# A change to a kernel

A Trainium2 kernel in raw Bass. Each change is traced through the code before it is run; then its result is given, and at the end why.

## The inputs

From the reference program:

~~~python
D_MODEL = 1024
BATCH = 1
SEQ = 256
DEPTH = 2
REL_BUCKETS = 32
REL_MAX_EXACT = 16
REL_MAX_DIST = 128
ATTN_HEADS = 8
GLA_HEADS = 4
GLA_DK = 64
GLA_DV = 128
GLA_RANK = 16
GLA_TAU = 16.0
GLA_CHUNK = 64
SWA_HEADS = ATTN_HEADS
SWA_KV_HEADS = 2
SWA_DH = 64
SWA_WINDOW = 128
MOBA_HEADS = ATTN_HEADS
MOBA_KV_HEADS = 2
MOBA_DH = 128
MOBA_BLOCK = 256
MOBA_TOPK = 3
MOBA_Q_CHUNK = 32
EPS = 1e-6
A_WIDTH = GLA_HEADS * GLA_DV
B_WIDTH = SWA_HEADS * SWA_DH
C_WIDTH = MOBA_HEADS * MOBA_DH
EVEN_WIDTH = A_WIDTH + B_WIDTH
EVEN_SPLITS = (GLA_HEADS * GLA_DK, GLA_HEADS * GLA_DK, A_WIDTH, GLA_RANK, A_WIDTH,
               B_WIDTH, SWA_KV_HEADS * SWA_DH, SWA_KV_HEADS * SWA_DH, B_WIDTH)
EVEN_COLS = 2832
ODD_SPLITS = (C_WIDTH, MOBA_KV_HEADS * MOBA_DH, MOBA_KV_HEADS * MOBA_DH, C_WIDTH)
ODD_COLS = 2560
N_EVEN = (DEPTH + 1) // 2
N_ODD = DEPTH // 2
PLE_DIM = 256
N_EVEN_2 = (DEPTH + 1) // 2
N_ODD_2 = DEPTH // 2
DA_HEADS = 4
DA_HEAD_DIM = 64
ROPE_THETA = 500000.0
def setup_inputs(seed=0):
    out = dict(first_inputs(seed))
    for name, value in second_inputs(seed + 1).items():
        if name != "x":
            out[name + "_2"] = value
    for name, value in third_inputs(seed + 2).items():
        if name != "x":
            out[name + "_3"] = value
    return out
def setup_inputs(seed=0):
    import zlib
    import numpy as np
    out = dict(_drawn_inputs(seed))
    spreads = {}
    factors = {'c_ln_b_2': 2.748,
     'attn_norm_g_3': 2.7,
     'mla_q_norm_g_3': 8.0,
     'mla_kv_norm_g_3': 8.0,
     'ffn_norm_g_3': 4.087,
     'final_norm_g_3': 2.979}
    for name, (base, spread) in spreads.items():
        noise = np.random.default_rng([zlib.crc32(name.encode()), seed]).standard_normal(out[name].shape)
        drawn = base * np.exp(spread * noise) if base else spread * noise
        out[name] = jnp.asarray(drawn.astype(out[name].dtype))
    for name, factor in factors.items():
        out[name] = (out[name] * factor).astype(out[name].dtype)
    return out
~~~

## The kernel

This version passes the check below. Parts that the changes do not touch are left out, as marked.

~~~python
import concourse.bass as bass
from concourse import mybir
F32 = mybir.dt.float32
F32R = mybir.dt.float32r
I32 = mybir.dt.int32
U32 = mybir.dt.uint32
ALU = mybir.AluOpType
ACT = mybir.ActivationFunctionType
AX_X = mybir.AxisListType.X
ENG = mybir.EngineType
ds = bass.ds
P = 128
D = 1024
KT = D // P
SEQ = 256
NT = SEQ // P
# ... lines 17 to 25 left out
NEXP = 8
TOPK3 = 64
NEG = -1.0e30
SLOTS = 128
# ... lines 30 to 44 left out
    for name, width in fields:
        table[name] = (at, width)
        at += width
    return table, at
# ... lines 49 to 55 stand in the diff
    ("final2", 8))
ROWS, N_ROWS = layout(("gla", P), ("subln", P), ("sinks", 8), ("lambda", 256), ("freq", 8))
WIDE_ROWS = ("final1", "lng", "lnb", "final2", "final3")
class Prog:
# ... lines 60 to 66 left out
        other.chunk, other.again = self.chunk, AHEAD + MOE_CHUNKS
        return other
    def tell(self, ins, sem):
        ins.then_inc(sem, 1)
        self.sent[sem.num] = self.sent.get(sem.num, 0) + 1
    def told(self, sem):
        return sem, self.sent[sem.num]
    def next(self, sem, by=1):
        self.passed[sem.num] = self.passed.get(sem.num, 0) + by
        return sem, self.passed[sem.num]
    def step(self, ins):
        self.tell(ins, self.own)
    def join(self):
        self.e.wait_ge(*self.told(self.own))
def last_layer(X):
    return 1 + NEXP + (NEXP if X.again else 0)
class Flow:
    def __init__(self, nc, name):
        def sem(what):
            return nc.alloc_semaphore(f"{name}_{what}")
        self.landed = [[sem(f"landed{k}_{half}") for half in range(2)] for k in range(RING)]
        self.high_made, self.split, self.used = sem("high_made"), sem("split"), sem("used")
        self.silu, self.acted, self.act_turned = sem("silu"), sem("acted"), sem("act_turned")
        self.act_high, self.act_low = sem("act_high"), sem("act_low")
        self.chosen, self.product, self.part_high, self.part_low = (
            sem("chosen"), sem("product_made"), sem("part_high"), sem("part_low"))
        self.weighted, self.w_turned, self.gates_made, self.spread_made, self.kept = (
# ... lines 94 to 108 stand in the diff
        def buf(name, shape, dtype=F32):
            return nc.alloc_sbuf_tensor(name, shape, dtype)
        self.ring = buf("ring", [P, RING, CHUNK])
        self.high = buf("high", [P, RING, CHUNK], F32R)
        self.low = buf("low", [P, RING, CHUNK], F32R)
# ... lines 114 to 121 left out
        self.mix = buf("mix", [P, NT, D])
        work_at = nc.sbuf_base
        self.work = buf("work", [P, WORK])
        self.spread = nc.alloc_sbuf_tensor_at("spread", [P, NEXP, SEQ], F32R, offset=work_at + 4 * SPREAD)
        self.logit = buf("logit", [P, 2, NT, KEYS3])
        self.probT = buf("probT", [P, 2, NT * NT, P])
        self.probM = buf("probM", [META, 2, NT, P])
        self.small = buf("small", [P, 256])
        self.both_gains = self.small[:, 224:240]
# ... lines 131 to 139 stand in the diff
        at, width = CONSTS[name]
        return self.consts[0:rows, at:at + width]
    def col(self, name, k):
# ... lines 143 to 157 left out
    def tokens(self, lo, width):
# ... lines 159 to 163 left out
def stream_part(k, flow, first, last, offset):
    sp, stream = k.nc.sync, k.a["stream"]
    def load(n, turn):
        for half in range(2):
            if type(turn) is not int or n >= RING:
                sp.wait_ge(flow.split, turn * (2 * RING) + (2 * (n - RING) + half + 1))
            cols = slice(half * HALF, (half + 1) * HALF)
            sp.dma_start(k.ring[:, n % RING, cols], stream[turn * RING + (n + offset), :, cols]).then_inc(
# ... lines 172 to 178 left out
        with k.nc.Fori(0, turns, engines=(ENG.SP,)) as r:
# ... lines 180 to 184 left out
def split_high(A, k, flow, c, i=0, halves=(0, 1)):
    slot = c % RING
    for half in halves:
# ... lines 188 to 191 left out
        A.e.copy(k.high[:, slot, cols], k.ring[:, slot, cols]).then_inc(flow.high_made, 1)
def split_low(V, k, flow, c, i=0, halves=(0, 1)):
    slot = c % RING
    for half in halves:
        cols = slice(half * HALF, (half + 1) * HALF)
        V.e.wait_ge(flow.high_made, i * (2 * RING) + (2 * c + half + 1))
        V.e.tensor_tensor(k.low[:, slot, cols], k.ring[:, slot, cols], k.high[:, slot, cols].bitcast(F32),
                          ALU.subtract).then_inc(flow.split, 1)
def wait_split(T, flow, c, i=0):
    T.e.wait_ge(flow.split, i * (2 * RING) + (2 * c + 2))
# ... lines 202 to 205 left out
    T.e.matmul(out, x[0], w[0], start=start, stop=False, **more)
    T.e.matmul(out, x[0], w[1], start=False, stop=False, **more)
    return T.e.matmul(out, x[1], w[0], start=False, stop=stop, **more)
def split_high_next(A, k, c, halves=(0, 1)):
    if c < k.n_chunks + A.again:
        split_high(A, k, k.main, c, 0, halves)
def split_low_next(V, k, c, halves=(0, 1)):
# ... lines 213 to 217 left out
def turn_pe(T, k, src, tiles, k_tiles, freed="parts_low", at=0):
# ... lines 219 to 223 left out
        for n, kt in enumerate(ks):
# ... lines 225 to 236 left out
def turn_act(A, k, tiles, k_tiles, high, gain=None, at=0, k0=0):
    width = sum(tiles)
    for b, ks in enumerate(turn_banks(tiles, k_tiles)):
        A.e.wait_ge(*A.next(k.s["turned"]))
        for n, kt in enumerate(ks):
# ... lines 242 to 245 left out
def turn_dve(V, k, tiles, k_tiles, dst, gain=None, at=0, k0=0):
    width = sum(tiles)
    high, low = dst
    for b, ks in enumerate(turn_banks(tiles, k_tiles)):
        V.e.wait_ge(*V.next(k.s["parts_high"]))
        for n, kt in enumerate(ks):
# ... lines 252 to 255 left out
def parts_made(T, k):
    T.e.wait_ge(k.s["parts_low"], T.passed[k.s["parts_low"].num])
def preload(A, k, func):
    A.e.activation(k.small[0:1, 218:219], k.small[0:1, 216:217], func)
def newton(V, k, out, var, scratch, done=None):
    V.e.wait_ge(*V.next(k.s["root"]))
# ... lines 262 to 284 left out
        kt = 2 * b + n
        ins = T.e.transpose(k.ps[:, 4 + b, (n * NT + t) * P:(n * NT + t + 1) * P], k.h[:, t, kt * P:(kt + 1) * P],
                            k.const("ident"))
    return ins
def turn_pair(T, k, b, turned="turned"):
    turn_columns(T, k, b, 0)
    T.tell(turn_columns(T, k, b, 1), k.s[turned])
def turn_first(T, k, turned="turned"):
    turn_pair(T, k, 0, turned)
    turn_pair(T, k, 1, turned)
def turn_last(T, k, t, turned="turned"):
    for b in (2, 3):
        ins = turn_columns(T, k, b, t)
# ... lines 298 to 300 left out
    turn_dve(V, k, TWO, 4, k.xT, gain, at=4)
def turn_last_dve(V, k, gain):
    turn_dve(V, k, TWO, 4, tuple(part[:, 4:8, :] for part in k.xT), gain, at=6, k0=4)
def first_products(T, k, sem, bank):
    c = T.chunk
    high, low = k.xT
    parts = k.s["parts_low"]
    def products(t, kts):
        for kt in kts:
# ... lines 310 to 336 left out
def first_pairs_pe(T, k, tiles):
    c = T.chunk
    high, low = k.xT
# ... lines 340 to 353 left out
        for kt in range(KT):
# ... lines 355 to 361 left out
        ins = A.e.activation(k.work[:, SCR + t * 512:SCR + (t + 1) * 512], k.h[:, t, cols], ACT.Square,
                             accum_out=squares_of(k, 0)[:, 2 * half + t:2 * half + t + 1])
    return ins
def root_act(A, k, out):
    A.e.wait_ge(*A.next(k.s["var_made"]))
    A.tell(A.e.activation(out, var_of(k), ACT.Sqrt), k.s["root"])
def roots_act(A, k, twice):
    if twice:
        A.e.wait_ge(*A.next(k.s["gained"]))
# ... lines 371 to 376 left out
def deferred_act(A, k, gain, sem, first, last, twice=False, start=False):
    turn_act(A, k, TWO, 4, k.xT[0], gain, at=4)
    if start:
        split_high(A, k, k.main, A.chunk)
    A.e.wait_ge(sem, A.passed.get(sem.num, 0) + first)
# ... lines 382 to 384 left out
    if start:
        A.e.wait_ge(k.s["x_last"], 16)
    else:
        A.e.wait_ge(*A.next(sem, last))
# ... lines 389 to 393 left out
def scaled(A, k):
    A.e.wait_ge(*A.next(k.s["scaled"]))
def mean_dve(V, k):
    ss, var = squares_of(k, 0), var_of(k)
    V.e.wait_ge(*V.next(k.s["squared"]))
    V.step(V.e.tensor_tensor(var, ss[:, 0:2], ss[:, 2:4], ALU.add))
    V.join()
    V.tell(V.e.tensor_scalar(var, var, 1.0 / D, 1e-6, ALU.mult, ALU.add), k.s["var_made"])
# ... lines 402 to 406 left out
def scale_twice_dve(V, k):
    gained, r1, r = gained_of(k), first_scale_of(k), scale_of(k)
    V.e.wait_ge(*V.next(k.s["final_loaded"], 16))
    for t in range(NT):
        ins = V.e.tensor_tensor(gained[:, t, :], k.h[:, t, :], k.wide[:, 0, :], ALU.mult)
# ... lines 412 to 415 left out
    V.e.wait_ge(*V.next(k.s["squared"]))
# ... lines 417 to 420 left out
    V.tell(V.e.tensor_scalar(var, var, 1.0 / D, 1e-6, ALU.mult, ALU.add), k.s["var_made"])
    newton(V, k, r, var, tmp)
    V.join()
    V.tell(V.e.tensor_tensor(r, r, r1, ALU.mult), k.s["scaled"])
    V.e.wait_ge(*V.told(k.s["gained"]))
    for t in range(NT):
        V.step(V.e.tensor_scalar(k.h[:, t, :], gained[:, t, :], r1[:, t:t + 1], None, ALU.mult))
def load_row_act(A, k, name):
    at = WIDE_ROWS.index(name)
    A.e.dma_start(k.wide[:, 0, :], k.a["wide_rows"][:, at * D:(at + 1) * D].to_broadcast([P, D])).then_inc(
# ... lines 431 to 433 left out
def meta_square_act(A, k):
    A.e.wait_ge(k.s["spatial_loaded"], 64)
    A.tell(A.e.activation(k.work[0:META, 6144 + D:6144 + 2 * D], meta_of(k), ACT.Square,
                          accum_out=k.small[0:META, 52:53]), k.s["squared"])
def meta_var_dve(V, k):
    V.e.wait_ge(*V.next(k.s["squared"]))
    V.tell(V.e.tensor_scalar(k.small[0:META, 53:54], k.small[0:META, 52:53], 1.0 / D, 1e-6, ALU.mult, ALU.add),
           k.s["var_made"])
def meta_root_act(A, k):
    A.e.wait_ge(*A.next(k.s["var_made"]))
# ... lines 444 to 448 left out
    V.tell(V.e.tensor_scalar(meta_of(k), meta_of(k), r, None, ALU.mult), k.s["normed"])
def meta_pe(T, k):
    T.e.wait_ge(*T.next(k.s["normed"]))
    for kt in range(KT):
        ins = T.e.transpose(k.ps[:, 7, kt * META:(kt + 1) * META], meta_of(k)[:, kt * P:(kt + 1) * P],
                            k.const("ident", META)[:, 0:META])
    T.tell(ins, k.s["meta_turned"])
def meta_parts_dve(V, k):
    scaled_rows = k.work[:, 6144 + D:6144 + D + KT * META].rearrange("p (k m) -> p k m", k=KT)
    high, low = (part[:, :, SEQ:KEYS3] for part in k.xT)
    V.e.wait_ge(*V.next(k.s["meta_turned"]))
# ... lines 460 to 464 left out
    V.tell(V.e.tensor_tensor(low, scaled_rows, high.bitcast(F32), ALU.subtract), k.s["meta_parts"])
def gated_pe(T, k, flow, x, c0, u, y, between):
    ps = k.ps
    high, low = (part[:, 0:512].rearrange("p (f s) -> p f s", f=2) for part in k.smallT)
    act = k.area(SWI, 2, NT, P)
    ident = k.const("ident")
    def up(f, c, i=0, turned=None):
        wait_split(T, flow, c, i)
        for kt in range(KT):
# ... lines 474 to 477 left out
    def turn(f, i):
        T.e.wait_ge(flow.acted, i * 2 + (22 * u + f + 1))
        ins = T.e.transpose(ps[:, 6 + f, 0:P], act[:, f, 0, :], ident)
# ... lines 481 to 483 left out
        for half in range(2):
# ... lines 485 to 487 left out
    def turn_round(i, start=False):
        turn(0, i)
        up(0, c0 + 2, i, 1)
        wait_split(T, flow, c0 + 3, i)
        down(0, c0 + 3, i, start)
        down(1, c0 + 3, i, start).then_inc(flow.used, 1)
        up(1, c0 + 4, i)
# ... lines 495 to 500 stand in the diff
    turn(0, FG - 1)
    turn(1, FG - 1)
    between(1)
# ... lines 504 to 506 left out
def gated_act(A, k, flow, c0, u, split, between):
    ps, n = k.ps, P
    silu = k.area(SWI + 512, 2, NT, P)
    high = k.smallT[0][:, 0:512].rearrange("p (f s) -> p f s", f=2)
    hidden = ps[:, 4:6, :].rearrange("p f (t m w) -> p f t m w", t=NT, m=2)
    def activate(f, c, i, more):
        A.e.wait_ge(flow.used, i * RING + (c + 1))
        if type(more) is not int or u:
            A.e.wait_ge(flow.acted, more * 2 + (22 * u + f - 1))
        A.e.activation(silu[:, f, 0, :], hidden[:, f, 0, 0, :], ACT.Silu).then_inc(flow.silu, 1)
    def parts(f, i):
        A.e.wait_ge(flow.act_turned, i * 2 + (22 * u + f + 1))
        A.e.copy(high[:, f, 0:n], ps[:, 6 + f, 0:n]).then_inc(flow.act_high, 1)
# ... lines 520 to 536 left out
def gated_dve(V, k, flow, c0, u, split, between):
    ps, n = k.ps, P
    act, silu = k.area(SWI, 2, NT, P), k.area(SWI + 512, 2, NT, P)
    high, low = (part[:, 0:512].rearrange("p (f s) -> p f s", f=2) for part in k.smallT)
# ... lines 541 to 545 left out
    def parts(f, i):
        V.e.wait_ge(flow.act_high, i * 2 + (22 * u + f + 1))
        V.e.tensor_tensor(low[:, f, 0:n], ps[:, 6 + f, 0:n], high[:, f, 0:n].bitcast(F32), ALU.subtract).then_inc(
            flow.act_low, 1)
    split(V, k, flow, c0 + AHEAD)
    activate(0, 0)
# ... lines 552 to 557 stand in the diff
        parts(1, i)
        activate(0, i + 1)
        split(V, k, flow, c0 + 3 + AHEAD, i)
        split(V, k, flow, c0 + 4 + AHEAD, i)
# ... lines 562 to 571 left out
def dense_pe(T, k, u):
    high, low = k.xT
    flow, c0 = k.main, T.chunk
    acts = hidden_of(k)[2]
    sem, parts = k.s["added"], k.s["parts_low"]
    def products(f, c, m, kts):
        for kt in kts:
# ... lines 579 to 582 left out
    def first():
        T.e.wait_ge(flow.split, 2 * c0 + 1)
        T.e.wait_ge(sem, T.passed[sem.num] - 1)
# ... lines 586 to 588 left out
        T.e.wait_ge(sem, T.passed[sem.num])
# ... lines 590 to 597 left out
    def up(f, c, i=0):
# ... lines 599 to 602 left out
    def sums(f, t, half, c, start=False, stop=False):
# ... lines 604 to 621 left out
        return sums(1, t, half, c, stop=True)
# ... lines 623 to 625 left out
    T.e.wait_ge(*T.next(k.s["diagonal"]))
    for t in range(NT):
        ins = T.e.matmul(k.ps[:, 6, t * P:(t + 1) * P], k.const("tril")[:, P - 1:P].to_broadcast([P, P]),
                         scale_rows(k)[1][:, t, :], start=True, stop=True)
# ... lines 630 to 640 left out
    T.e.wait_ge(*T.next(k.s["ffn_added"], 2))
# ... lines 642 to 647 left out
def skip_split(A, k, flow, c, i=0):
    if type(i) is not int or c < k.n_chunks + A.again:
        split_high(A, k, flow, c, i)
def skip_split_low(V, k, flow, c, i=0):
    if type(i) is not int or c < k.n_chunks + V.again:
        split_low(V, k, flow, c, i)
def dense_act(A, k, u):
    flow, c0 = k.main, A.chunk
    places, sums, (high, low) = hidden_of(k)
# ... lines 657 to 659 left out
    def parts(f, i):
        A.e.wait_ge(flow.acted, i * 2 + (22 * u + f + 1))
        A.e.wait_ge(flow.used, i * RING + (c0 + 1))
        A.e.copy(high[:, f, :], places[:, f, :]).then_inc(flow.act_high, 1)
# ... lines 664 to 680 left out
def dense_dve(V, k, u):
    flow, c0 = k.main, V.chunk
    places, sums, (high, low) = hidden_of(k)
    spread, diagonal = scale_rows(k)
    def scale(f, i, c):
        V.e.wait_ge(flow.used, i * RING + c + 1)
        V.e.tensor_tensor(places[:, f, :], sums[:, f, 0, :], spread, ALU.mult).then_inc(flow.act_turned, 1)
# ... lines 688 to 690 left out
    def parts(f, i):
        V.e.wait_ge(flow.act_high, i * 2 + (22 * u + f + 1))
        V.e.tensor_tensor(low[:, f, :], places[:, f, :], high[:, f, :].bitcast(F32), ALU.subtract).then_inc(
            flow.act_low, 1)
    V.e.wait_ge(*V.told(k.s["scaled"]))
    for t in range(NT):
        ins = V.e.tensor_scalar(diagonal[:, t, :], k.const("ident"), scale_of(k)[:, t:t + 1], None, ALU.mult)
# ... lines 698 to 775 left out
def jobs_act(A, k, jobs, banks, part):
    for n in part:
        turned = A.next(k.s["heads_turned"])
# ... lines 779 to 781 left out
def jobs_dve(V, k, jobs, banks, part):
    for n in part:
        turned = V.next(k.s["heads_turned"])
        if n % 2 == 0:
            V.e.wait_ge(*turned)
            V.tell(V.e.tensor_copy(*job_copy(k, banks, n, jobs[n])), k.s["heads_v"])
# ... lines 788 to 790 left out
class Steps:
# ... lines 792 to 808 left out
    def got(self, k, h):
        bank, at = self.outs[h % 2]
        return k.ps[:, bank, at:at + NT * self.dv]
def step_pe(T, k, a, s):
    ident = k.const("ident")
# ... lines 814 to 821 left out
    if h >= 0:
# ... lines 823 to 826 left out
        for t in range(NT):
            out = a.got(k, h)[:, t * a.dv:(t + 1) * a.dv]
            last = len(a.blocks) - NT + t
            for b in range(last + 1):
                if a.blocks[b][1] == P:
                    left, n = k.probT[:, h % 2, n, :], n + 1
                else:
                    left = k.probM[:, h % 2, t, :]
# ... lines 835 to 837 left out
    if 0 <= h < a.heads:
        bank, at = a.prob[h % 2]
# ... lines 840 to 861 left out
        ins = A.e.activation(L, L, ACT.Exp, bias=nmax[:, s, t:t + 1], accum_out=total[:, s, t:t + 1])
    if a.sink is not None:
        ins = A.e.activation(extra[:, s, :], nmax[:, s, :], ACT.Exp, bias=a.sink(s))
    A.tell(ins, k.s["soft"])
def spread_act(A, k, a, s):
# ... lines 867 to 869 left out
    bank, at = a.prob[h % 2]
# ... lines 871 to 873 left out
    ins = A.e.copy(k.probT[:, h % 2, 0:3, :].rearrange("p b w -> p (b w)"), k.ps[:, bank, at:at + 3 * P])
    if a.meta:
        ins = A.e.copy(k.probM[:, h % 2, :, :].rearrange("p b w -> p (b w)"), a.meta_rows(k))
# ... lines 877 to 890 left out
        ins = V.e.tensor_reduce(nmax[:, s, t:t + 1], a.logits_of(k, s, t), AX_X, ALU.max, negate=True)
# ... lines 892 to 896 left out
        ins = V.e.tensor_scalar(nmax[:, s, :], extra[:, s, :], -1.0, None, ALU.mult)
# ... lines 898 to 913 left out
    ins = V.e.tensor_tensor(a.out(h), got, total[:, h, :].unsqueeze(2).to_broadcast([P, NT, a.dv]), ALU.mult)
# ... lines 915 to 917 left out
        ins = V.e.tensor_tensor(a.out(h), a.out(h), a.gate(h), ALU.mult)
# ... lines 919 to 951 left out
        ins = T.e.matmul(k.ps[0:8, 6 + kind, 0:BIAS], k.small[0:33, 192:200], bucket[:, kind, 0:BIAS],
                         start=True, stop=True)
# ... lines 954 to 974 left out
def chunk_pe(T, k, m, tiles, after=None):
    c = T.chunk
    high, low = k.xT
# ... lines 978 to 984 left out
        for kt in range(KT):
# ... lines 986 to 992 left out
def evac_act(A, k, dst, m, func=None, at=None, r=None):
# ... lines 994 to 997 left out
        ins = A.e.activation(dst[:, :, at:at + CW], got, func or ACT.Copy)
# ... lines 999 to 1003 left out
def half_pe(T, k, n, part):
    c, t, bank = T.chunk, n % NT, n % 3
    high, low = k.xT
# ... lines 1007 to 1010 left out
    for kt in range(2 * part, 2 * part + 2):
        at = 4 * (n // 4) + kt
        x = tuple(half[:, at, t * P:(t + 1) * P] for half in k.xT)
        ins = times(T, k.ps[:, bank, :], x, weights(k, c, kt * 512, 512), kt == 0, kt == 3)
# ... lines 1015 to 1027 left out
    V.tell(V.e.tensor_tensor(k.h[:, t, cols], k.h[:, t, cols], k.ps[:, n % 3, :], ALU.add), k.s["added"])
def last_halves_pe(T, k, router=False):
    added = k.s["added"]
# ... lines 1031 to 1062 left out
    V.tell(V.e.tensor_scalar(ss, ss, 1.0 / P, 1e-6, ALU.mult, ALU.add), k.s["var_made"])
# ... lines 1064 to 1079 left out
        self.up, self.downT = k.work[0:16, 4608:4864], k.work[0:16, 4864:5120]
# ... lines 1081 to 1115 left out
    for kt in range(KT):
        w = tuple(part[:, kt, :] for part in g.down_parts)
        ins = times(T, k.ps[0:16, 2, 0:SEQ], w, (k.xT[0][:, kt, 0:SEQ], k.xT[1][:, kt, 0:SEQ]), kt == 0, kt == KT - 1)
# ... lines 1119 to 1122 left out
        ins = T.e.matmul(k.ps[:, 3, t * 256:(t + 1) * 256], g.downT[:, t * P:(t + 1) * P], g.up, start=True, stop=True)
# ... lines 1124 to 1208 left out
    turn_pe(T, k, k.mix_tile, TWO, 4, at=1)
# ... lines 1210 to 1230 left out
    evac_act(A, k, g.pr, 0, r=r)
# ... lines 1232 to 1238 left out
    A.step(A.e.activation(g.t1, g.t1, ACT.Exp, scale=-1.0))
    A.join()
    A.tell(A.e.activation(g.t1, g.t1, ACT.Ln, bias=1.0), s["logged"])
    evac_act(A, k, g.pr, 1, r=r)
# ... lines 1243 to 1245 left out
    evac_act(A, k, g.pr, 2, r=r)
# ... lines 1247 to 1249 left out
    A.e.activation(g.t2, g.b, ACT.Exp, scale=-1.0)
# ... lines 1251 to 1575 left out
def weight_dve(V, k):
    lam = k.row("lambda").rearrange("p (a b d) -> p a b d", a=2, b=2)
    prod = k.wide[:, 1, 0:128].rearrange("p (a d) -> p a d", a=2)
# ... lines 1579 to 1779 left out
def ple_gate_pe(T, k, m):
    c = T.chunk
    high, low = k.xT
# ... lines 1783 to 1816 left out
def ple_act(A, k, gain, twice=False):
# ... lines 1818 to 1843 left out
    added = A.passed.get(k.s["prod_out"].num, 0)
# ... lines 1845 to 1969 left out
def spatial_dve(V, k):
# ... lines 1971 to 1982 left out
    V.e.wait_ge(k.s["spatial_loaded"], 64)
    V.e.wait_ge(*V.told(k.s["centred"]))
# ... lines 1985 to 1987 left out
    V.e.wait_ge(*V.next(k.s["var_sq"]))
# ... lines 1989 to 2000 left out
    def groups(pair):
        V.e.wait_ge(*V.next(k.s["gated_mm"]))
# ... lines 2003 to 2030 left out
class Route:
    def __init__(self, k):
        at = [MOE]
        def area(*shape):
            v = k.area(at[0], *shape)
            at[0] += shape[0] * (shape[1] if len(shape) == 2 else 1)
            return v
        self.rw, self.lg, self.top = area(KT, 8), area(NT, 8), area(NT, 8)
        self.idx, self.idf = area(NT, 8).bitcast(U32), area(NT, 8)
        self.gates, self.place, self.place2, self.chosen = area(NT, 8), area(NT, 9), area(NT, 9), area(NT, 8)
        self.pick, self.most, self.ones = area(NT, 8), area(2), area(P)
        self.more = self.most[:, 1:2].bitcast(I32)
        self.xs = k.proj[:, 0:KT * SEQ].rearrange("p (k s) -> p k s", k=KT)
def router_operand_act(A, k, half):
    xs = Route(k).xs
    A.e.wait_ge(k.s["heads_turned"], A.next(k.s["heads_turned"], 2)[1] - 1)
# ... lines 2047 to 2051 left out
def router_operand_dve(V, k, half):
    xs = Route(k).xs
    V.e.wait_ge(*V.next(k.s["heads_turned"], 2))
# ... lines 2055 to 2059 left out
def route_pe(T, k):
# ... lines 2061 to 2067 left out
    T.e.wait_ge(s["added"], T.passed[s["added"].num] - 1)
    turn_last(T, k, 0, "heads_turned")
    T.e.wait_ge(*T.next(s["router_loaded"], 16))
    T.e.wait_ge(*T.next(s["xs_act"]))
    T.e.wait_ge(*T.next(s["xs_dve"]))
    scores(range(4))
    T.e.wait_ge(s["added"], T.passed[s["added"].num])
    turn_last(T, k, 1, "heads_turned")
    T.e.wait_ge(*T.next(s["xs_act"]))
    T.e.wait_ge(*T.next(s["xs_dve"]))
    T.tell(scores(range(4, 8)), s["route_made"])
    T.e.wait_ge(*T.next(s["chosen_made"]))
# ... lines 2080 to 2085 left out
    T.e.wait_ge(*T.next(s["normed"]))
def route_act(A, k):
    r, s = Route(k), k.s
    A.e.dma_start(r.rw, k.a["router_w_2"][0].rearrange("(k p) e -> p k e", p=P)).then_inc(s["router_loaded"], 16)
    router_operand_act(A, k, 0)
    A.e.wait_ge(s["added"], A.passed[s["added"].num] + 6)
# ... lines 2092 to 2094 left out
    A.e.wait_ge(*A.next(s["added"], 8))
    A.join()
    A.tell(square_act(A, k, 1), s["squared"])
    root_act(A, k, scale_of(k))
    preload(A, k, ACT.Exp)
    scaled(A, k)
    for t in range(NT):
        ins = A.e.activation(k.mix[:, t, :], k.h[:, t, :], ACT.Copy, scale=scale_of(k)[:, t:t + 1])
# ... lines 2103 to 2108 stand in the diff
    scale_h_dve(V, k)
    V.e.wait_ge(*V.next(s["route_made"]))
    V.step(V.e.tensor_copy(r.lg, ps[:, 3, 0:16].rearrange("p (t e) -> p t e", t=NT)))
# ... lines 2112 to 2133 left out
    V.e.wait_ge(*V.next(s["expd"]))
# ... lines 2135 to 2145 left out
    V.e.wait_ge(*V.next(s["counted"]))
# ... lines 2147 to 2149 left out
    V.step(V.e.tensor_scalar(r.more, r.most[:, 0:1], 0.5, None, ALU.is_gt))
    V.step(V.e.tensor_scalar(r.place, r.place, 1.0, None, ALU.subtract))
    V.join()
    V.tell(V.e.tensor_scalar(r.place2, r.place, float(SLOTS), None, ALU.subtract), s["routed"])
class Moe:
# ... lines 2155 to 2160 stand in the diff
    def out(self, e):
        return self.outs[:, e * D:(e + 1) * D]
    def rows(self, e):
        return self.out(e).rearrange("p (n w) -> p n w", n=KT)
def slot_tokens(k, u):
    return tuple(part[:, :, u * SLOTS:(u + 1) * SLOTS] for part in k.xT)
# ... lines 2167 to 2172 left out
def moe_pe(T, k, flow, c0, u0, read=None):
    m, ps, kept = Moe(k), k.ps, (NEXP - 1 if T.again else 0)
    def gather(bank, n):
        for kt in range(4 * n, 4 * n + 4):
            for t in range(NT):
                ins = T.e.matmul(ps[:, bank, (kt % 4) * P:(kt % 4 + 1) * P], k.mix[:, t, kt * P:(kt + 1) * P],
                                 m.sel[:, t, :], start=(t == 0), stop=(t == NT - 1))
        T.tell(ins, flow.product)
    def turn_weighted(n):
        T.e.wait_ge(*T.next(flow.weighted))
        if n:
            T.e.wait_ge(*T.next(flow.spread_made))
        for g in range(8):
# ... lines 2186 to 2194 stand in the diff
        more = read()
    for e in range(NEXP):
        u = e % 2
        T.e.wait_ge(*T.next(flow.part_low, 2))
        if e >= 2:
            T.e.wait_ge(flow.kept, kept + e - 1)
# ... lines 2201 to 2212 stand in the diff
    T.e.wait_ge(*T.next(flow.spread_made))
    for e in range(NEXP):
        T.e.wait_ge(*T.next(flow.part_low))
# ... lines 2216 to 2226 left out
def moe_act(A, k, flow, c0, u0, read=None):
    m, ps, more = Moe(k), k.ps, None
    def high(u, bank, n):
        A.e.wait_ge(*A.next(flow.product))
        for kt in range(4 * n, 4 * n + 4):
            ins = A.e.activation(slot_tokens(k, u)[0][:, kt, :], ps[:, bank, (kt % 4) * P:(kt % 4 + 1) * P], ACT.Copy,
                                 scale=k.col("ffn1", kt))
        A.tell(ins, flow.part_high)
    def gates(n):
        A.e.wait_ge(*A.next(flow.w_turned))
        for e in range(4):
            ins = A.e.activation(k.work[:, SCR + e * SEQ:SCR + (e + 1) * SEQ],
                                 ps[:, e // 2, e % 2 * SEQ:(e % 2 + 1) * SEQ], ACT.Copy,
                                 accum_out=m.gate[:, 4 * n + e:4 * n + e + 1])
        if n:
            A.join()
# ... lines 2243 to 2253 stand in the diff
            gates(n)
            if n == 0:
                A.e.wait_ge(*A.told(flow.gates_made))
                rows(0, m.rows(0))
        gated_act(A, k, flow, c0 + e * FFN_CHUNKS, u0 + e, split_high, between)
        if e < NEXP - 1:
            A.e.wait_ge(flow.used, c0 + (e + 1) * FFN_CHUNKS)
            A.tell(A.e.copy(m.out(e), ps[:, 2 * u:2 * u + 2, :].rearrange("p b w -> p (b w)")), flow.kept)
        if e == 0 and read is not None:
            A.e.wait_ge(*A.next(k.s["routed"]))
            more = read()
    A.e.wait_ge(flow.used, c0 + MOE_CHUNKS - 1)
    A.e.wait_ge(*A.told(flow.gates_made))
    for e in range(1, NEXP):
        if e >= 2:
            A.e.wait_ge(*A.next(flow.product))
        if e == NEXP - 1:
            A.e.wait_ge(flow.used, c0 + MOE_CHUNKS)
        rows(e, m.rows(e) if e < NEXP - 1 else out_sums(k, e))
# ... lines 2273 to 2279 stand in the diff
        V.tell(ins, flow.chosen)
    def weigh(n):
        for e in range(4 * n, 4 * n + 4):
            for t in range(NT):
                ins = V.e.tensor_scalar(m.weighted[:, e * NT + t, :], m.slots, place[:, t, e:e + 1],
                                        gates[:, t, e:e + 1], ALU.is_equal, ALU.mult)
        V.tell(ins, flow.weighted)
    def spread(n):
# ... lines 2288 to 2292 left out
    def low(u, bank, n):
        V.e.wait_ge(*V.next(flow.part_high))
        for kt in range(4 * n, 4 * n + 4):
            ins = V.e.scalar_tensor_tensor(slot_tokens(k, u)[1][:, kt, :], ps[:, bank, (kt % 4) * P:(kt % 4 + 1) * P],
                                           k.col("ffn1", kt), slot_tokens(k, u)[0][:, kt, :].bitcast(F32),
                                           ALU.mult, ALU.subtract)
        V.tell(ins, flow.part_low)
    def rows(e, src):
        high, low_part = out_parts(k, e)
# ... lines 2302 to 2317 stand in the diff
            if (e, n) == (NEXP - 2, 1):
                weigh(0)
            if (e, n) == (NEXP - 1, 0):
                weigh(1)
                rows(0, m.rows(0))
        gated_dve(V, k, flow, c0 + e * FFN_CHUNKS, u0 + e, split_low, between)
        if e == 0 and read is not None:
            V.e.wait_ge(*V.told(k.s["routed"]))
            more = read()
    for e in range(1, NEXP):
        rows(e, m.rows(e) if e < NEXP - 1 else out_sums(k, e))
    return more
def moe_add_dve(V, k, turn):
# ... lines 2331 to 2337 stand in the diff
    return k.nc.values_load(Route(k).more[0:1, 0:1], engines=(engine,), min_val=0, max_val=1)
def moe_again_pe(T, k):
    T.e.wait_ge(*T.next(k.main.moe_added, 4))
    ident = k.const("ident")
    T.e.transpose(k.ps[:, 4, 0:P], ident, ident).then_inc(k.main.used, AHEAD)
# ... lines 2343 to 2345 left out
def moe_again_act(A, k):
    A.e.wait_ge(*A.next(k.main.moe_added, 4))
# ... lines 2348 to 2361 left out
def after_experts_pe(T, k):
    T.e.wait_ge(*T.next(k.main.moe_added, 2))
# ... lines 2364 to 2378 left out
def block2_pe(T, k):
# ... lines 2380 to 2384 left out
    more = moe_pe(T, k, k.main, T.chunk, 1, lambda: overflow(k, ENG.PE))
    T.chunk += MOE_CHUNKS
    return more
def block2_act(A, k):
# ... lines 2389 to 2397 left out
    more = moe_act(A, k, k.main, A.chunk, 1, lambda: overflow(k, ENG.Activation))
    A.chunk += MOE_CHUNKS
    return more
def block2_dve(V, k):
# ... lines 2402 to 2416 left out
    more = moe_dve(V, k, k.main, V.chunk, 1, r.gates, r.place, lambda: overflow(k, ENG.DVE))
# ... lines 2418 to 2466 left out
JOB_BANKS, INDEX_BANKS, MLA_BANKS, DSA_BANKS = (3, 4, 5), (6, 7), (3, 4, 5), (3, 4)
# ... lines 2468 to 2515 left out
def choose_dve(V, k, b3, s):
# ... lines 2517 to 2521 left out
    if s < 8:
# ... lines 2523 to 2525 left out
        for t in range(NT):
            left = b3.left[:, at[t]:at[t] + b3.keys[t]]
# ... lines 2528 to 2594 left out
def block3_pe(T, k):
# ... lines 2596 to 2610 left out
    index = Jobs(T, k, b3.index_jobs, INDEX_BANKS)
# ... lines 2612 to 2671 left out
def block3_act(A, k):
# ... lines 2673 to 2711 left out
    A.e.wait_ge(*A.next(k.s["kr_turned"]))
# ... lines 2713 to 2760 left out
    A.e.wait_ge(*A.next(k.s["ffn_added"], 2))
    A.step(square_act(A, k, 0))
    preload(A, k, ACT.Sqrt)
    A.e.wait_ge(*A.next(k.s["ffn_added"], 2))
# ... lines 2765 to 2768 left out
    gained = gained_of(k)
# ... lines 2770 to 2772 left out
    A.e.dma_start(out[:, 1, :], k.h[:, 1, :]).then_inc(k.s["out_stored"], 16)
def block3_dve(V, k):
# ... lines 2775 to 2795 left out
    V.e.wait_ge(*V.next(k.s["ki_turned"]))
# ... lines 2797 to 2799 left out
    V.e.wait_ge(*V.next(k.s["small_out"], 8))
# ... lines 2801 to 2835 left out
    gained = gained_of(k)
    V.e.wait_ge(*V.next(k.s["final_loaded"], 16))
    for half in range(2):
        cols = slice(half * 512, (half + 1) * 512)
        for t in range(NT):
            dense_out_dve(V, k, t, half)
        V.e.wait_ge(*V.told(k.s["ffn_added"]))
        for t in range(NT):
            V.step(V.e.tensor_tensor(gained[:, t, cols], k.h[:, t, cols], k.wide[:, 0, cols], ALU.mult))
# ... lines 2845 to 2850 stand in the diff
    evac = N_IN1 + N_ODD + N_IN2 + N_OUT + N_CIN + N_OUT
    meta = b3.prm.unsqueeze(1)
    G.e.wait_ge(k.s["evac"], evac + 1)
    rope3(G, k, b3.pr[:, :, 160:224], 1, 32, 0, scratch)
# ... lines 2855 to 2873 left out
def tensor_program(k):
    T = Prog(k.nc.tensor, None)
    block1_pe(T, k)
    more = block2_pe(T, k)
# ... lines 2878 to 2885 left out
def scalar_program(k):
# ... lines 2887 to 2889 left out
    more = block2_act(A, k)
# ... lines 2891 to 2898 left out
def vector_program(k):
# ... lines 2900 to 2902 left out
    more = block2_dve(V, k)
# ... lines 2904 to 2908 left out
        moe_again_dve(over, k)
        after_experts_dve(over, k)
        block3_dve(over, k)
# ... lines 2912 to 2917 stand in the diff
    sp, part = k.nc.sync, k.moe_at + MOE_CHUNKS + AHEAD
    set_up_sync(k)
    stream_part(k, k.main, 0, part, 0)
    sp.wait_ge(k.s["routed"], 1)
    more = overflow(k, ENG.SP)
# ... lines 2923 to 2928 left out
def store_rows_sync(k):
    k.nc.sync.wait_ge(k.s["final_done"], 1)
# ... lines 2931 to 2939 left out
def shape_constants():
    import math
    import numpy as np
    i = np.arange(P)
    k = np.zeros((P, N_CONST), np.float32)
    def put(name, value):
# ... lines 2946 to 2951 stand in the diff
    put("half", i[:, None] // 64 == np.arange(2)[None, :])
    put("tril", i[:, None] <= i[None, :])
    q = i[:, None, None] + P * np.arange(NT)[None, :, None]
    seen = np.where(np.arange(SEQ)[None, None, :] <= q, 0.0, NEG)
    put("causal", np.concatenate([seen[:, 0, 0:P], seen[:, 1, :]], axis=1))
# ... lines 2957 to 2978 left out
def weight_stream(w):
# ... lines 2980 to 3010 left out
    def mixed(a):
        return np.concatenate([a[:, 0:1536], a[:, 2048:3072], a[:, 1536:2048]], axis=1)
    def third(a, ukv, uq):
        first = np.concatenate([a[:, 256:416], a[:, 2464:2536], np.zeros((D, 24), a.dtype), a[:, 0:256]], axis=1)
# ... lines 3015 to 3033 left out
def small_arrays(w):
    import numpy as np
    cols = np.zeros((P, N_COLS), np.float32)
    def put(name, a, width):
        at = COLS[name][0]
        cols[:, at:at + width] = a.reshape(width, P).T
# ... lines 3040 to 3081 left out
~~~

## The check

Each version is built for the chip and then run in the instruction-level simulator with its race detector on. The run must end, and the outputs must be finite and agree with the reference within bounds. A version can fail by a data race, a semaphore race, a deadlock, NaN or inf, wrong values, a read of memory that it has not written, or a refusal by the build. The simulator fills memory that was never written with NaN and refuses most reads of bytes that still belong to an earlier tile.

## Change 1, to the kernel above

~~~diff
--- before.py
+++ after.py
@@ -49,7 +49,7 @@
 CONSTS, N_CONST = layout(
     ("ident", P), ("tri", P), ("same", P), ("half", 2), ("tril", P), ("causal", P + SEQ),
     ("causal3", P + META + KEYS3), ("cos16", 48), ("sin16", 48), ("cos32", 96), ("sin32", 96), ("experts", NEXP),
-    ("upto", P), ("slots", SLOTS))
+    ("upto", P), ("slots", SLOTS), ("tokens", NT))
 COLS, N_COLS = layout(
     ("norm0", 8), ("norm1", 8), ("mix0", 8), ("mix1", 8), ("ffn0", 8), ("ffn1", 8), ("ple0", 8), ("ple1", 8),
     ("attn3", 8), ("ffn3", 8), ("q3", 2), ("kv3", 1), ("conv", 12), ("bs", 8), ("final1", 8),
@@ -94,15 +94,16 @@
             sem("weighted"), sem("weighted_turned"), sem("gates_made"), sem("spread_made"), sem("expert_kept"))
         self.moe_added = sem("moe_added")
 SIGNALS = (
-    "added angled angles_made bias_loaded bias_made centred chosen_made cleared conv_high conv_low conv_made "
-    "conv_z copied counted diagonal diff down_high down_loaded down_made down_ready down_split ends evac expd "
-    "exped exps ffn_added ffn_made final_done final_loaded gained gated gated_mm gla_done gla_made gla_scored "
-    "half_made heads_a heads_turned heads_v idx_added idx_made index_roped kd_made ke_made kept ki_copied "
-    "ki_turned kr_copied kr_turned kv_added left line_stored logged masked masked_l meta_parts meta_turned mixed "
-    "mla_roped normed ones_set out_stored outed p_loaded params parts_high parts_low plain pool_roped "
-    "probs_turned prod prod_out qk_roped reduced relu_made root route_made routed router_loaded rows_stored0 "
-    "rows_stored1 scale_spread scaled scored small_made small_out soft spatial_done spatial_loaded spread squared "
-    "states summed topped turned var_made var_sq weighed wsn_ready x_first x_last xs_act xs_dve z_made z_scaled").split()
+    "added all_chosen angled angles_made bias_loaded bias_made centred chosen_made cleared conv_high conv_low "
+    "conv_made conv_z copied counted diagonal diff down_high down_loaded down_made down_ready down_split ends "
+    "evac expd exped exps ffn_added ffn_made final_done final_loaded gained gated gated_mm gla_done gla_made "
+    "gla_scored half_made heads_a heads_turned heads_v idx_added idx_made index_roped indices_made kd_made "
+    "ke_made kept ki_copied ki_turned kr_copied kr_turned kv_added left line_stored logged masked masked_l "
+    "meta_parts meta_turned mixed mla_roped normed ones_set out_stored outed p_loaded params parts_high parts_low "
+    "plain pool_roped probs_turned prod prod_out qk_roped reduced relu_made root route_made routed router_loaded "
+    "rows_stored0 rows_stored1 scale_spread scaled scored small_made small_out soft spatial_done spatial_loaded "
+    "spread squared states summed tokens_stored topped turned var_made var_sq weighed wsn_ready x_first x_last "
+    "xs_act xs_dve z_made z_scaled").split()
 class Kernel:
     def __init__(self, nc, args, out):
         self.nc, self.a, self.out = nc, args, out
@@ -131,9 +132,11 @@
         self.ps = nc.alloc_psum_tensor("ps", [P, 8, 512], F32)
         self.bias_line = nc.dram_tensor("bias_line", [2, 8 * BIAS], F32).ap()
         self.bias_rows = nc.dram_tensor("bias_rows", [P, 2 * 8 * BIAS], F32).ap()
+        self.token_rows = nc.dram_tensor("token_rows", [SEQ, D], F32).ap()
         self.n_chunks = args["stream"].shape[0]
         self.moe_at = N_IN1 + 2 * N_OUT + N_ODD + N_IN2 + FFN_CHUNKS + 3 * N_OUT + 1 + N_CIN
         self.main = Flow(nc, "chunk")
+        self.rows_gathered = [nc.alloc_semaphore(f"rows_gathered{u}") for u in range(2)]
         self.s = {name: nc.alloc_semaphore(name) for name in SIGNALS}
         self.steps = {x: nc.alloc_semaphore(f"{x}_steps") for x in ("act", "dve", "pool")}
     def const(self, name, rows=P):
@@ -495,6 +498,7 @@
     up(0, c0)
     between(0)
     up(1, c0 + 1)
+    between(2)
     turn_round(0, True)
     with k.nc.Fori(1, FG - 1, engines=(ENG.PE,)) as i:
         turn_round(i)
@@ -552,6 +556,7 @@
     between(0)
     split(V, k, flow, c0 + 1 + AHEAD)
     activate(1, 0)
+    between(2)
     with k.nc.Fori(0, FG - 1, engines=(ENG.DVE,)) as i:
         parts(0, i)
         split(V, k, flow, c0 + 2 + AHEAD, i)
@@ -2103,6 +2108,8 @@
     A.tell(ins, s["normed"])
     A.e.wait_ge(*A.next(s["diff"]))
     A.tell(A.e.activation(k.small[:, 212:214], k.small[:, 210:212], ACT.Exp), s["expd"])
+    A.e.wait_ge(*A.told(s["expd"]))
+    A.e.dma_start(k.token_rows.rearrange("(t p) d -> p t d", p=P), k.mix[:, :, :]).then_inc(s["tokens_stored"], 16)
 def route_dve(V, k):
     r, ps, s, sm = Route(k), k.ps, k.s, k.small
     experts = k.const("experts")
@@ -2155,6 +2162,8 @@
     def __init__(self, k):
         self.sel, self.spread = k.area(1024, NT, P), k.spread
         self.weighted = k.area(4096, NEXP * NT, P)
+        self.chosen = self.weighted
+        self.index = k.small[:, 192:200].bitcast(U32)
         self.gate = k.small[:, 56:64]
         self.outs = k.proj[:, 0:NEXP * D]
         self.slots = k.const("slots")
@@ -2186,9 +2195,29 @@
             ins = T.e.transpose(ps[:, g // 4, (g % 4) * P:(g % 4 + 1) * P], m.weighted[:, 8 * n + g, :],
                                 k.const("ident"))
         T.tell(ins, flow.w_turned)
-    T.e.wait_ge(*T.next(flow.chosen))
-    gather(2, 0)
-    gather(3, 1)
+    def indices(first):
+        T.e.wait_ge(*T.next(k.s["all_chosen"]))
+        for e in range(first, NEXP):
+            for t in range(NT):
+                ins = T.e.matmul(ps[:, 3, e:e + 1], m.chosen[:, e * NT + t, :], k.const("tokens")[:, t:t + 1],
+                                 start=(t == 0), stop=(t == NT - 1))
+        T.tell(ins, flow.product)
+    def turn_rows(e, bank, n):
+        if n == 0:
+            sem = k.rows_gathered[e % 2]
+            T.e.wait_ge(*T.next(sem, 16))
+        for kt in range(4 * n, 4 * n + 4):
+            ins = T.e.transpose(ps[:, bank, (kt % 4) * P:(kt % 4 + 1) * P], k.mix[:, e % 2, kt * P:(kt + 1) * P],
+                                k.const("ident"))
+        T.tell(ins, flow.product)
+    if T.again:
+        indices(0)
+        turn_rows(0, 2, 0)
+        turn_rows(0, 3, 1)
+    else:
+        T.e.wait_ge(*T.next(flow.chosen))
+        gather(2, 0)
+        gather(3, 1)
     more = None
     if read is not None:
         T.e.wait_ge(*T.next(k.s["routed"]))
@@ -2201,12 +2230,17 @@
         def between(n):
             if n == 0 and e:
                 T.e.wait_ge(flow.kept, kept + e)
-            if e == NEXP - 1:
+            late = e == 0 and not T.again
+            if n == 2:
+                if late:
+                    indices(1)
+            elif e == NEXP - 1:
                 turn_weighted(n)
-                return
-            if n == 0:
-                T.e.wait_ge(*T.next(flow.chosen))
-            gather(2 - 2 * u + n, n)
+            elif not late:
+                turn_rows(e + 1, 2 - 2 * u + n, n)
+            elif n == 1:
+                turn_rows(e + 1, 2, 0)
+                turn_rows(e + 1, 3, 1)
         x = slot_tokens(k, u)
         gated_pe(T, k, flow, lambda kt: (x[0][:, kt, :], x[1][:, kt, :]), c0 + e * FFN_CHUNKS, u0 + e,
                  lambda half: ps[:, 2 * u + half, :], between).then_inc(flow.used, 1)
@@ -2243,11 +2277,19 @@
         A.tell(ins, flow.gates_made)
     def rows(e, src):
         A.tell(A.e.activation(out_parts(k, e)[0], src, ACT.Copy, scale=m.gate[:, e:e + 1]), flow.part_high)
+    if A.again:
+        A.next(flow.product)
     high(0, 2, 0)
     high(0, 3, 1)
     for e in range(NEXP):
         u = e % 2
         def between(n):
+            if e == 0 and not A.again:
+                if n == 1:
+                    A.next(flow.product)
+                    high(1, 2, 0)
+                    high(1, 3, 1)
+                return
             if e < NEXP - 1:
                 high(1 - u, 2 - 2 * u + n, n)
                 return
@@ -2273,7 +2315,7 @@
     return more
 def moe_dve(V, k, flow, c0, u0, gates, place, read=None):
     m, ps, more = Moe(k), k.ps, None
-    product = 3 * NEXP + 2 if V.again else 0
+    product = 3 * NEXP + 3 if V.again else 0
     def choose(e):
         for t in range(NT):
             ins = V.e.tensor_scalar(m.sel[:, t, :], m.slots, place[:, t, e:e + 1], None, ALU.is_equal)
@@ -2302,16 +2344,28 @@
         V.e.wait_ge(*V.next(flow.part_high))
         V.tell(V.e.scalar_tensor_tensor(low_part, src, m.gate[:, e:e + 1], high.bitcast(F32), ALU.mult, ALU.subtract),
                flow.part_low)
-    choose(0)
+    def indices(count, first):
+        V.e.wait_ge(flow.product, product + count)
+        V.tell(V.e.tensor_copy(m.index[:, first:NEXP], ps[:, 3, first:NEXP]), k.s["indices_made"])
+    if V.again:
+        indices(1, 0)
+    else:
+        choose(0)
     low(0, 2, 0)
     low(0, 3, 1)
     for e in range(NEXP):
         u = e % 2
-        if e < NEXP - 1:
-            V.e.wait_ge(flow.product, product + 2 * (e + 1))
-            choose(e + 1)
         def between(n):
-            if e < NEXP - 1:
+            late = e == 0 and not V.again
+            if n == 2:
+                if late:
+                    indices(3, 1)
+                return
+            if late:
+                if n == 1:
+                    low(1, 2, 0)
+                    low(1, 3, 1)
+            elif e < NEXP - 1:
                 low(1 - u, 2 - 2 * u + n, n)
             else:
                 spread(n)
@@ -2331,7 +2385,7 @@
     for half in range(2):
         cols = slice(half * 512, (half + 1) * 512)
         for t in range(NT):
-            V.e.wait_ge(k.main.product, turn * (3 * NEXP + 2) + 3 * NEXP - 2 + 2 * half + t + 1)
+            V.e.wait_ge(k.main.product, turn * (3 * NEXP + 3) + 3 * NEXP - 1 + 2 * half + t + 1)
             V.tell(V.e.tensor_tensor(k.h[:, t, cols], k.h[:, t, cols], token_sums(k, half, t), ALU.add),
                    k.main.moe_added)
 def overflow(k, engine):
@@ -2845,6 +2899,28 @@
     r = scale_h_dve(V, k)
     V.e.wait_ge(*V.told(k.s["scaled"]))
     V.tell(V.e.tensor_scalar(k.h[:, 0, :], gained[:, 0, :], r[:, 0:1], None, ALU.mult), k.s["final_done"])
+def gathers_pool(G, k, turn):
+    m, flow, r = Moe(k), k.main, Route(k)
+    place, first = (r.place, r.place2)[turn], 1 - turn
+    for e in range(first, NEXP):
+        for t in range(NT):
+            ins = G.e.tensor_scalar(m.chosen[:, e * NT + t, :], m.slots, place[:, t, e:e + 1], None, ALU.is_equal)
+    G.tell(ins, k.s["all_chosen"])
+    G.e.wait_ge(k.s["tokens_stored"], 16)
+    G.e.wait_ge(*G.next(k.s["indices_made"]))
+    for e in range(first, NEXP):
+        if e >= 3 - first:
+            G.e.wait_ge(flow.product, turn * (3 * NEXP + 3) + 3 + 2 * (e - 2))
+        G.e.indirect_dma_start(k.mix[:, e % 2, :], None, k.token_rows,
+                               bass.IndirectOffsetOnAxis(ap=m.index[:, e:e + 1], axis=0)).then_inc(
+                                   k.rows_gathered[e % 2], 16)
+def experts_pool(G, k):
+    G.e.wait_ge(*G.next(k.s["routed"]))
+    more = overflow(k, ENG.Pool)
+    gathers_pool(G, k, 0)
+    with k.nc.If(more > 0):
+        G.e.wait_ge(k.main.moe_added, 4)
+        gathers_pool(G, k, 1)
 def block3_pool(G, k):
     b3 = Third(k)
     scratch = k.proj[:, 6368:6880]
@@ -2912,6 +2988,7 @@
 def gpsimd_program(k):
     G = Prog(k.nc.gpsimd, k.steps["pool"])
     angles_pool(G, k)
+    experts_pool(G, k)
     block3_pool(G, k)
     G.e.wait_ge(k.s["out_stored"], 32)
 def sync_program(k):
@@ -2946,6 +3023,7 @@
         at, width = CONSTS[name]
         k[:, at:at + width] = value.reshape(P, width)
     put("ident", np.eye(P))
+    put("tokens", i[:, None] + P * np.arange(NT)[None, :])
     same = i[:, None] // 64 == i[None, :] // 64
     put("tri", same & (i[:, None] <= i[None, :]))
     put("same", same)
~~~

### Trace

1. The hunks in order.
 - Constants: `("tokens", NT)` adds two columns to `consts`.
 - `SIGNALS`: adds `all_chosen`, `indices_made`, `tokens_stored`.
 - `Kernel`: adds DRAM `token_rows` [256, 1024] and two semaphores `rows_gathered`.
 - `gated_pe` and `gated_dve`: add `between(2)`.
 - `route_act`: stores `mix` to `token_rows`.
 - `Moe`: `chosen` aliases `weighted` (work columns 4096 to 6143); `index` is `small[:, 192:200]`.
 - `moe_pe`: `indices` uses bank 3; `turn_rows` replaces most `gather` calls.
 - `moe_act`, `moe_dve`, `moe_add_dve`: new product counts, 27 per turn instead of 26; the per-expert `choose` and its product wait go.
 - Pool: `gathers_pool` and `experts_pool`, called before `block3_pool`.
 - `shape_constants`: fills `tokens`.

2. Are the indices right? `chosen` is [tokens, slots] one-hot and `tokens[:, t]` is i + 128t. The two matmuls per expert, `start=(t == 0), stop=(t == NT - 1)`, give the token number of each slot. Each column finishes before the next column's start clears the bank's bits, so no partial sum is lost. An empty slot yields 0 and gathers row 0, a finite row; its `weighted` entry is zero, so its gate is zero. The store `"(t p) d -> p t d"` puts token t·128+p at that row, which agrees with the constant.

3. Is the token store ordered after the writes of `mix`? ScalarE writes both halves, then the Exp that tells `expd`, and `A.e.wait_ge(*A.told(s["expd"]))` precedes the DMA. The Trainium skill calls ScalarE's queue strict FIFO, and the wait is on an engine instruction's completion. Pool waits `tokens_stored` at 16 before it reads DRAM or overwrites `mix`. This closes.

4. Product counts, turn 0. PE tells 1 and 2 for the two gathers, 3 for `indices(1)`, 4 and 5 for expert 1's rows, up to 17 for expert 7. ScalarE takes 1 and 2, skips 3 with `A.next(flow.product)`, and takes 4 and 5 in `between(1)` of expert 0. DVE waits for 3 in `indices(3, 1)`. Six rows tells follow to 23, and `moe_add_dve` waits 23+1 to 23+4 = 27. The old constants were 22 and 26; both moved by the one extra tell.

5. Bank 3 at expert 0: expert 0's `gather(3, 1)` is read by ScalarE and DVE. PE passes `T.next(flow.part_low, 2)` before `between(2)`, so both reads are over before `indices(1)` writes. DVE copies columns 1 to 7 and tells `indices_made`. PE next writes bank 3 in `turn_rows(1, 3, 1)`, after `rows_gathered[1]`, which only Pool's gather after `indices_made` can raise. The output of expert 0 is in banks 0 and 1. No conflict.

6. Can turn 0 deadlock? PE's `between(2)` needs `all_chosen`; Pool tells it after `routed` alone. PE raises the hidden products before `between(2)`, and DVE's `activate(1, 0)` precedes its own `between(2)`. DVE then waits for product 3, which PE reaches without a DVE step beyond splits already made. No cycle appears.

7. The alias `chosen = weighted`: Pool writes it after `routed`. DVE's `weigh(0)` in expert 6 comes after DVE waited for product 3, which follows PE's reads of `chosen`. In a second turn Pool waits `moe_added` at 4, after the old `turn_weighted` reads. Other users of work columns 4096 to 6143 before `routed`, and other users of `small[:, 192:200]`, stand partly in left-out lines; the printed bias matmul reads those small columns, and its place in time is not printed.

8. Removed DVE wait `product + 2 * (e + 1)`: it guarded `sel` against reuse. `sel` is now written once per kernel by `choose(0)`, so nothing else hangs on it. `flow.chosen` is told once and awaited once.

9. `mix` reuse in turn 0, with `first` = 1, so the guard is `e >= 2`. Expert 1 goes to half 1, after `indices_made`, hence after product 3, hence after the gathers read `mix`. Expert 2 goes to half 0 with a wait for 3, already met. Expert 3 goes to half 1 with a wait for 5, which is after `turn_rows(1)`. Expert 7 waits 3+10 = 13, which is after `turn_rows(5)`. `rows_gathered[1]` has one DMA in flight at a time, 16, 32, 48, 64; `rows_gathered[0]` likewise to 48. Turn 0 closes.

10. `mix` reuse in turn 1, with `first` = 0, so `if e >= 3 - first` is `e >= 3`. Expert 0 goes to half 0 and expert 1 to half 1. Does expert 2 wait before it writes half 0? The formula would give 27+3 = 30, exactly the second tell of `turn_rows(0)`, but the guard skips it for e = 2. Nothing else stands between the three `indirect_dma_start` lines. `indices_made` came before all three.

11. Consequence in turn 1: expert 0's and expert 2's DMAs both write `k.mix[:, 0, :]`, and PE's `turn_rows(0)` reads it, with no order among them. The Trainium skill states that two DMAs on one engine or queue are not ordered, and only the completion semaphore orders them. Both also add 16 to `rows_gathered[0]`, so PE's next wait, 48+16 = 64, can be met by a mix of the two increments. The skill page on DMA warns of just this sharing.

12. Is turn 1 reached? `with k.nc.If(more > 0)` enters when an expert has more than 0.5 tokens: `V.e.tensor_scalar(r.more, r.most[:, 0:1], 0.5, None, ALU.is_gt)`. Once the branch is entered the fault holds on every schedule.

13. Other legality: GpSimd `tensor_scalar` is SBUF to SBUF; the index copy reads PSUM on VectorE; the indirect DMA issues from GpSimd. All are allowed.

14. Weighing: the first turn closes in counts, banks and buffers. The overflow turn has an unguarded overwrite of `mix` half 0 by expert 2's gather, along with a shared semaphore; the overlapping writes come first, at issue. The forecast is a data race if the overflow branch runs.

Verdict before the run: it fails with a data race (chance of passing: 36 in 100).

### Result

The version failed with a data race.

~~~text
RaceCondition: Single-core race (core 0)
WRITE(mix) without proper synchronization with prior op WRITE(mix) that updates rows_gathered0 to 64, but this WRITE only waited on rows_gathered0 >= 48. Both are SDMA packets (numbered per (queue, engine) ring, over the whole run, in the order their producers registered them): prior is packets on SWDGE queue 0 (qPoolDynamic) engines 0,1,2,3,4,5,6,7,8,9,10,11,12,13,14,15 (#7 on engine 0); current is packets on SWDGE queue 0 (qPoolDynamic) engines 0,1,2,3,4,5,6,7,8,9,10,11,12,13,14,15 (#9 on engine 0): same ring (engine 0), but no packet from #7 up to (not including) #9 carries DMB or WB, and a [cut]
Prior Instruction I-19849 :  PL DMACopy out=[dt.float32@mix_set:[[2048, 128], [1, 1024]]] in=[dt.float32@token_rows_set:[[1024, 256], [1, 1024]], dt.uint32@small_set+192:[[256, 128], [1, 1]], R[Pool_last_index_19847]] queue=qPoolDynamic mode=Copy oob_is_err=True cce_op=AluOpType.bypass single_packet=False ant_dge_precooked=False  update:S[rows_gathered0]+=16
Current Instruction I-19855 :  PL DMACopy out=[dt.float32@mix_set:[[2048, 128], [1, 1024]]] in=[dt.float32@token_rows_set:[[1024, 256], [1, 1024]], dt.uint32@small_set+194:[[256, 128], [1, 1]], R[Pool_last_index_19853]] queue=qPoolDynamic mode=Copy oob_is_err=True cce_op=AluOpType.bypass single_packet=False ant_dge_precooked=False  update:S[rows_gathered0]+=16
~~~

## Trying a fix

Steps 10 and 11 found it. I-19849 is turn 1's expert 0 gather (index column 192), raising `rows_gathered0` to 64; I-19855 is expert 2's (194), covered only to 48. The message is cut. `if e >= 3 - first:` must admit expert 2, whose count, 30, is already right.

~~~diff
--- before.py
+++ after.py
@@ -2910,5 +2910,5 @@
     G.e.wait_ge(*G.next(k.s["indices_made"]))
     for e in range(first, NEXP):
-        if e >= 3 - first:
+        if e >= 2:
             G.e.wait_ge(flow.product, turn * (3 * NEXP + 3) + 3 + 2 * (e - 2))
         G.e.indirect_dma_start(k.mix[:, e % 2, :], None, k.token_rows,
~~~

In turn 1 expert 2's gather now waits for product 30, the second tell of `turn_rows(0)`, which follows PE's wait for `rows_gathered0` at 64. That orders it after the earlier write and its reads, and separates the increments. Turn 0 keeps its guard. PE reaches 30 needing only expert 0's gather, so no cycle appears. The remaining risk is a later fault in the overflow turn, such as ScalarE's product count across left-out lines. Chance of passing: 84 in 100.

The patched version passed the check.

The pass confirms that the wait for product 30 closes the race and that no later fault shows in the overflow turn, where the forecast had guessed at ScalarE's count in left-out lines; the patched version was not run on a chip. The patch cures the fault and keeps the whole change. It gives up only the unsafe overlap of expert 2's gather with expert 0's. The first turn still admits expert 2, so it needs no mending.

## Why change 1 failed

The deciding rule is in the message and on the DMA page of the Trainium skill: sharing a ring does not order two DMAs' writes, and the completion semaphore does. Before the change the printed expert code had no DMA into `mix`: ScalarE filled it for the experts in `route_act`, and `gather` read it by matmul in both turns. A chip could be harmed too, since expert 2's rows can replace expert 0's before PE reads them, and both increments feed one semaphore (not run).

The trace in hindsight. The forecast was right. Steps 10 and 11 decided it, and both hold. The message shows that the overflow turn runs. Step 7 left doubts in left-out lines about the work columns and `small[:, 192:200]`. The patched version keeps those lines and passes, which settles them for the simulator alone. PE's read of half 0 in step 11 is likely a second racing pair, not named by the message; the added wait removes it as well.

To carry over. When one gather loop serves two turns with different first experts, work out the guard for each turn, and check that each DMA that reuses a buffer half is ordered after that half's earlier write and its readers.
